# Transformer block with differential attention, a convolution branch and gated feed-forward

A Trainium2 kernel in Tile, and a series of changes to it. Each change is traced through the code, then its result is given.

The kernel builds a list of weight chunks, and `run_chunks` walks it: chunk t is multiplied while later chunks are loaded by DMA, rounded to a `hi` part on ScalarE and split into a `lo` part on VectorE or, for some chunks, by an accumulating DMA. Each product is the sum of `hi*hi`, `lo*hi` and `hi*lo` matmuls accumulated in PSUM. The feed-forward blocks use a seven-product scheme: a chunk of kind "s" (a pair) forms weight sums in a `wt` tile and holds seven rounded operands in a `wh` tile, while "g" and "u" chunks are plain products. Epilogues are generators that `resume()` advances between matmuls, and they also open and close some of the tile pools. Waits between engines and the reuse of slots are derived from the tile accesses; the code decides the order in which instructions are traced.

## The inputs

The reference program's inputs, by name, type and shape:

~~~text
x: float32 [1, 256, 2048]
norm1_g: float32 [1, 2048]
w_in: float32 [1, 2048, 5120]
q_norm_g: float32 [1, 128]
k_norm_g: float32 [1, 128]
lambda_q1: float32 [1, 128]
lambda_k1: float32 [1, 128]
lambda_q2: float32 [1, 128]
lambda_k2: float32 [1, 128]
subln_g: float32 [1, 256]
conv_w: float32 [1, 31, 1, 1024]
conv_b: float32 [1, 1024]
conv_ln_g: float32 [1, 1024]
conv_ln_b: float32 [1, 1024]
w_out: float32 [1, 2048, 2048]
norm2_g: float32 [1, 2048]
w_gate: float32 [1, 2048, 5632]
w_up: float32 [1, 2048, 5632]
w_down: float32 [1, 5632, 2048]
~~~

## The kernel

This version passes the check below. Parts that the changes do not touch are left out, as marked.

~~~python
import math
from collections import deque
from contextlib import ExitStack
import numpy as np
import concourse.bass as bass
import concourse.tile as tile
from concourse import mybir
from concourse.masks import make_identity
from concourse._compat import with_exitstack
F32 = mybir.dt.float32
F32R = mybir.dt.float32r
AF = mybir.ActivationFunctionType
ALU = mybir.AluOpType
AX = mybir.AxisListType
P = 128
D = 2048
S = 256
NM = S // P
CHUNK = 64
H = 4
DH = 128
E = 2 * DH
CC = 1024
NCT = CC // P
W = 31
FF = 5632
KD = D // P
N = 512
LINE = 128
EDGE = 320
EPS = 1e-6
LN_EPS = 1e-5
LAMBDA_INIT = 0.8 - 0.6 * math.exp(0.0)
THETA = 10000.0
MASKED = -1.0e30
ROWS = (("norm1_g", "g1", KD), ("norm2_g", "g2", KD), ("subln_g", "sg", 2),
        ("conv_b", "cb", NCT), ("conv_ln_g", "lg", NCT), ("conv_ln_b", "lb", NCT))
VECS = ("q_norm_g", "k_norm_g", "lambda_q1", "lambda_k1", "lambda_q2", "lambda_k2")
NR = sum(n for _, _, n in ROWS)
AT = {key: sum(n for _, _, n in ROWS[:i]) for i, (_, key, _) in enumerate(ROWS)}
NK = 2
WARM = 17
NARROW = 2
WIDE = 4
XLOADS = {0: range(0, 1), 2: range(1, 2), 4: range(2, 4), 6: range(4, 8), 8: range(8, 12), 10: range(12, 16)}
XSQUARES = 4
XWHOLE = 40
OPENING = 2 * NARROW + WIDE - NARROW + (KD - WIDE) // NK
CONV_TILES = 2
AHEAD = 2
RAW_BUFS = 5
AUX = 4
LAG = (1, 3, 3)
COPY_LAG = 2
HL_BUFS = 3
KTILE_US = 1.335
TAP_US = 0.396
CHAIN_US = 0.127
LO_US = 0.568
FGROUPS = (4, 4, 3)
HK = KD // 2
NS = 4
REST = [k for k in range(KD) if k % HK >= NS]
TWOS = [tuple(REST[i : i + 2]) for i in range(0, len(REST), 2)]
BY_DMA = dict(g=TWOS[:2], u=TWOS[1::2])
ORDER = "sggsggsuusuu"
ORDERS = {0: "gugsgsgsusuu", 1: "gsggsgsuusuu"}
HD = N // P
NDS = (4, 4, 3)
PASS_PAIRS = ((4, 4), (4, 4), (2, 3))
DORDERS = {4: (ORDER, ORDER), 3: ("gguusggsuu", "gsgsgsuuu")}
HD_LAG = 3
DOWN_BY_DMA = {4: (dict(g=(0, 1), u=(1,)),) * 2, 3: (dict(g=(), u=()), dict(g=(0, 1), u=()))}
Q1, Q6, Q7, Q5, Q2, Q4, Q3, QX = range(8)
PRODUCTS = ((Q6, 5, 1), (Q7, 6, 2), (Q5, 4, 3), (Q4, 3, 0), (Q1, 0, 5), (Q2, 1, 6), (Q3, 2, 4))
SUMMED = 4
HI_AHEAD, LO_AHEAD = 3, 2
PAIR_BUFS = 2
SILU_LAG = 1
FIRSTS = [sum(FGROUPS[: g + 1]) for g in range(len(FGROUPS))]
def rope_constants():
    inv = np.float32(THETA) ** (-np.arange(0, DH, 2, dtype=np.float32) / np.float32(DH))
    ang = np.arange(S, dtype=np.float32)[:, None] * inv[None, :].astype(np.float32)
    c, s = np.cos(ang), np.sin(ang)
    return np.ascontiguousarray(
        np.stack([np.concatenate([c, c], -1), np.concatenate([-s, s], -1)], 1).astype(np.float32)
    )
def w_in_columns():
    q, k, v, a, g = (np.arange(1024) + 1024 * i for i in range(5))
    c = CONV_TILES * P
    conv = [part[i : i + c] for i in range(0, CC, c) for part in (g, a)]
    return np.concatenate([*conv, k[:N], q[:N], k[N:], q[N:], v])
@with_exitstack
def tile_block(
    ctx: ExitStack,
    tc: tile.TileContext,
    x, xt, w_in, conv_w, w_out, w_gate, w_up, w_down, gains, vecs, rope, out,
):
    nc = tc.nc
    PSUM = bass.MemoryType.PSUM
    act, dve, pool, pe, sp = nc.scalar, nc.vector, nc.gpsimd, nc.tensor, nc.sync
    const = ctx.enter_context(tc.tile_pool(name="const", bufs=1))
    lhs = ctx.enter_context(tc.tile_pool(name="lhs", bufs=KD // 2))
    wp = ctx.enter_context(tc.tile_pool(name="wp", bufs=4))
    early = ctx.enter_context(tc.tile_pool(name="early", bufs=2))
    prestack, keepstack = ExitStack(), ExitStack()
    ctx.enter_context(tc.tile_pool(name="edge", bufs=1, side="right")).tile([P, EDGE // 4], F32, tag="edge", name="edge")
    keep = keepstack.enter_context(tc.tile_pool(name="keep", bufs=1, side="right"))
    small = keepstack.enter_context(tc.tile_pool(name="small", bufs=4, side="right"))
    pre = prestack.enter_context(tc.tile_pool(name="pre", bufs=2))
    acc_ps = ctx.enter_context(tc.tile_pool(name="acc", bufs=4, space=PSUM))
    aux_ps = ctx.enter_context(tc.tile_pool(name="aux", bufs=AUX, space=PSUM))
    h = [keep.tile([P, D], F32, tag=f"h{m}", name=f"h{m}") for m in range(NM)]
    away = ctx.enter_context(tc.tile_pool(name="away", bufs=1, space=bass.MemoryType.DRAM))
    hd = [away.tile([P, D], F32, tag=f"hd{m}", name=f"hd{m}") for m in range(NM)]
    ident = const.tile([P, P], F32, tag="ident", name="ident")
    make_identity(nc, ident)
    neghalf = const.tile([P, 8], F32, tag="neghalf", name="neghalf")
    pool.memset(neghalf, -0.5)
    def warm_up(n):
        warm = aux_ps.tile([P, N], F32, tag="aux", name="ps_warm")
        for _ in range(n):
            pe.transpose(warm[:, :P], ident, ident)
    warm_up(WARM)
    cols = const.tile([P, NR], F32, tag="cols", name="cols")
    act.dma_start(out=cols, in_=gains)
    act.copy(small.tile([P, 8], F32, tag="rsq", name="first"), neghalf)
    def col(key, k):
        return cols[:, AT[key] + k : AT[key] + k + 1]
    cw = pre.tile([P, LINE * 2], F32, tag="cw", name="cw", bufs=1)[:, : NCT * W].rearrange("p (c w) -> p c w", c=NCT)
    gcs = {}
    neg_lam = const.tile([P, 1], F32, tag="neg_lam", name="neg_lam")
    rt = pre.tile([P, NM, 2, DH], F32, tag="vb", name="rt")
    gb = pre.tile([P, 2, DH], F32, tag="att", name="gb", bufs=4)
    lamv = pre.tile([P, 4, DH], F32, tag="vc", name="lamv")
    def late_loads():
        sp.dma_start(out=cw.rearrange("p c w -> p (c w)"), in_=conv_w)
        for t, v in ((gb, vecs[:2]), (lamv, vecs[2:])):
            sp.dma_start(out=t, in_=v.rearrange("(o v) d -> o v d", o=1).to_broadcast(list(t.shape)))
        for m in range(NM):
            sp.dma_start(out=rt[:, m], in_=rope[m * P : (m + 1) * P])
    def late_constants():
# ... lines 143 to 147 left out
        for i, key in enumerate("qk"):
            for m in range(NM):
                t = pre.tile([P, 2, DH], F32, tag=f"gcs{key}{m}", name=f"gcs{key}{m}", bufs=1)
# ... lines 151 to 154 left out
        lp = pre.tile([P, 2, DH], F32, tag="att", name="lp", bufs=4)
# ... lines 156 to 159 left out
    ls = const.tile([P, 2], F32, tag="ls", name="ls")
    def negative_lambda():
        le = const.tile([P, 2], F32, tag="le", name="le")
        act.activation(le, ls, AF.Exp)
        pool.tensor_tensor(neg_lam, le[:, 1:2], le[:, 0:1], ALU.subtract)
        pool.tensor_scalar(neg_lam, neg_lam, 1.0, -LAMBDA_INIT, ALU.mult, ALU.add)
    def rsqrt_mean(dst, ss, n, eps):
        k = dst.shape[-1]
        t = small.tile([P, 8], F32, tag="rsq", name="rsq")
        pool.tensor_scalar(t[:, :k], ss, 1.0 / n, eps, ALU.mult, ALU.add)
        pool.tensor_tensor(dst, t[:, :k], neghalf[:, :k], ALU.pow)
    halves = {}
    def lhs_pair(pfx, k):
        if k % 2 == 0:
            halves[pfx] = lhs_two(pfx, k)
        return tuple(t[:, k % 2, :] for t in halves[pfx])
    def lhs_two(pfx, k):
        return tuple(lhs.tile([P, 2, S], F32R, tag=f"l{x}", name=f"{pfx}{x}{k}") for x in ("hi", "lo"))
    def split_scaled(pair, src, scale):
        hi, lo = pair
        act.activation(hi, src, AF.Copy, scale=scale)
        dve.scalar_tensor_tensor(lo, src, scale, hi.bitcast(F32), ALU.mult, ALU.subtract)
    running = []
    def start(gen):
        running.append(gen)
    def resume():
        chunks_done[0] += 1
        for g in list(running):
            if next(g, StopIteration) is StopIteration:
                running.remove(g)
    def lag(n):
        for _ in range(n):
            yield
    held = [0]
    def room(n, hold=0):
        while held[0] + n > AUX:
            yield
        held[0] += hold
# ... lines 198 to 200 left out
    def spend(us):
        credit[0] -= us
    def run_side():
        credit[0] = min(credit[0] + KTILE_US, KTILE_US)
        while side and credit[0] > 0:
            side_step()
    def side_step():
        two = side[:2]
        turn[0] += 1
        q = two[turn[0] % len(two)]
        spend(TAP_US if len(two) > 1 else TAP_US + CHAIN_US)
        q.popleft()()
        if not q:
            side.remove(q)
    chunks = []
    before = {}
    def block(w, cols, ks, xs, done=None, bkey=None, first=True, last=True, spare=False, cuts=()):
        ks = list(ks)
        cols = [(cols, N)] if isinstance(cols, int) else cols
# ... lines 220 to 231 left out
    def load_chunk(c):
        view = lambda t: t.rearrange("p (k n) -> p k n", n=c["width"])[:, : c["nk"]]
        c["view"] = view
        if c.get("spare_raw"):
            c["raw"] = view(early.tile([P, 4 * N], F32, tag="wb", name="raw")[:, : NK * N])
        else:
            c["raw"] = view(wp.tile([P, NK * N], F32, tag="raw", name="raw", bufs=RAW_BUFS))
        o = 0
        rows = c["w"].rearrange("(k p) n -> p k n", p=P)
        for col, n in c["cols"]:
            sp.dma_start(out=c["raw"][:, :, o : o + n], in_=rows[:, c["rows"], col : col + n])
            o += n
    def round_chunk(c):
        c["hi"] = c["view"](wp.tile([P, NK * N], F32R, tag="whi", name="whi", bufs=HL_BUFS))
        act.copy(c["hi"], c["raw"])
        if c["by_dma"]:
            c["lo"] = c["view"](wp.tile([P, NK * N], F32R, tag="wlo", name="wlo", bufs=HL_BUFS))
            act.activation(c["lo"], c["raw"], AF.Copy, scale=-1.0)
            pool.dma_start(out=c["lo"], in_=c["raw"].bitcast(F32R), accum_op=ALU.add)
    def split_chunk(c):
        if not c["by_dma"]:
            c["lo"] = c["view"](wp.tile([P, NK * N], F32R, tag="wlo", name="wlo", bufs=HL_BUFS))
            dve.tensor_tensor(c["lo"], c["raw"], c["hi"].bitcast(F32), ALU.subtract)
            spend(LO_US * c["nk"] * c["width"] / N)
    def operand(xs, k):
        while (pair := xs(k)) is None:
            while side:
                side_step()
            resume()
        return pair
    accs = {}
    def multiply(c):
        hi, lo = c["hi"], c["lo"]
        key = c["bkey"]
        if c["first"]:
            if c["spare"]:
# ... lines 268 to 270 left out
                accs[key] = [aux_ps.tile([P, N], F32, tag="aux", name="acc") for _ in range(NM)]
            else:
                accs[key] = [acc_ps.tile([P, N], F32, tag="acc", name="acc") for _ in range(NM)]
# ... lines 274 to 276 left out
        def first_half(m, j):
            ms = slice(m * P, (m + 1) * P)
            xhi, xlo = operand(c["xs"], c["k0"] + j)
            pe.matmul(ps[m], xhi[:, ms], hi[:, j, :], start=c["first"] and j == 0, stop=False)
            pe.matmul(ps[m], xlo[:, ms], hi[:, j, :], start=False, stop=False)
        def second_half(m, j):
            ms = slice(m * P, (m + 1) * P)
            xhi, _ = operand(c["xs"], c["k0"] + j)
            pe.matmul(ps[m], xhi[:, ms], lo[:, j, :], start=False, stop=c["last"] and j == nk - 1)
        if c is chunks[-1]:
            for m in range(NM):
                for half in (first_half, second_half):
                    for j in range(nk):
                        half(m, j)
        else:
            for j in range(nk):
                for m in range(NM):
                    first_half(m, j)
            resume()
            run_side()
            for m in range(NM):
                for j in range(nk):
                    second_half(m, j)
        resume()
        run_side()
        if c["done"]:
            start(c["done"](ps))
    def multiply_wide(c):
# ... lines 305 to 307 left out
        for ps, ms, cs in outs:
            pe.matmul(ps, xhi[:, ms], c["hi"][:, 0, cs], start=False, stop=False)
            pe.matmul(ps, xlo[:, ms], c["hi"][:, 0, cs], start=False, stop=False)
        resume()
        run_side()
        for ps, ms, cs in outs:
            pe.matmul(ps, xhi[:, ms], c["lo"][:, 0, cs], start=False, stop=False)
        resume()
        run_side()
    def run_chunks():
        n = len(chunks)
        i = j = 0
        pairs = [k for k in range(n) if chunks[k].get("kind") == "s"]
        raws = [k for k in range(n) if chunks[k].get("kind") != "s" and not chunks[k].get("spare_raw")]
        loaded, split = set(), set()
        def load(k):
            if k not in loaded:
                loaded.add(k)
                if k in before:
                    before[k]()
                chunks[k]["load" if chunks[k].get("kind") != "s" else "fetch"](chunks[k])
        def split_next():
            chunks[j]["split"](chunks[j])
            split.add(j)
        ahead = [[k for k in which if k >= pairs[2]] for which in (raws, pairs)]
        place = [{k: a for a, k in enumerate(which)} for which in (raws, pairs)]
        def freed(side, t):
            which, bufs = ((raws, RAW_BUFS), (pairs, PAIR_BUFS))[side]
            if not ahead[side] or pairs[2] - 1 not in loaded:
                return None
            k = which[place[side][ahead[side][0]] - bufs]
            return k if k in split and (t >= k or not chunks[k]["by_dma"]) else None
        def load_freed(t):
            while True:
                ready = [(k, side) for side in range(2) if (k := freed(side, t)) is not None]
                if not ready:
                    return
                load(ahead[min(ready)[1]].pop(0))
        for t in range(n):
            hi_lead, lo_lead = lead(t)
            while j < min(i, t + 1 + lo_lead):
                split_next()
                j += 1
            load_freed(t)
            while i < min(n, t + 1 + hi_lead):
                load(i)
                for which in ahead:
                    if i in which:
                        which.remove(i)
                chunks[i]["round"](chunks[i])
                i += 1
                if hi_lead == lo_lead:
                    split_next()
                    j += 1
            while j < min(n, t + 1 + lo_lead):
                split_next()
                j += 1
            load_freed(t)
            chunks[t]["multiply"](chunks[t])
            if chunks[t].get("prompt") and chunks[t]["done"]:
                resume()
        while running:
            resume()
    xT = {}
    rstd1s = const.tile([P, NM], F32, tag="rstd1", name="rstd1")
    rstd1 = [rstd1s[:, m : m + 1] for m in range(NM)]
    eps1s = const.tile([P, NM], F32, tag="eps1", name="eps1")
    eps1 = [eps1s[:, m : m + 1] for m in range(NM)]
    def square_sum(src, accum, **kw):
        junk = keep.tile([P, N], F32, tag="junk", name="junk")
        act.activation(junk[:, : src.shape[-1]], src, AF.Square, accum_out=accum, **kw)
    qkT = {key: pre.tile([P, 2 * H, S], F32, tag=f"{key}T", name=f"{key}T", bufs=1) for key in "qk"}
    def x_load(ks):
        half = qkT["qk"[ks[0] // 8]]
        sp.dma_start(out=half[:, ks[0] % 8 : ks[-1] % 8 + 1, :], in_=xt[:, ks[0] : ks[-1] + 1, :])
    def x_split(ks):
        for k in ks:
            xT[k] = lhs_pair("x", k)
            split_scaled(xT[k], qkT["qk"[k // 8]][:, k % 8, :], col("g1", k))
    def x_square(n):
        part = lambda i: qkT["qk"[i // 2]][:, i % 2 * XSQUARES : (i % 2 + 1) * XSQUARES, :]
        act.activation(part(n), part(n), AF.Square)
        if n:
            dve.tensor_tensor(part(0), part(0), part(n), ALU.add)
    def x_norm():
        for n in range(KD // XSQUARES):
            while len(xT) < (n + 1) * XSQUARES:
                yield
            x_square(n)
# ... lines 397 to 402 left out
        ps = aux_ps.tile([P, N], F32, tag="aux", name="ps_n")
# ... lines 404 to 406 left out
        ss = small.tile([P, NM], F32, tag="ss1", name="ss1")
        act.copy(ss, ps[:, :NM])
        act.activation(small.tile([P, 8], F32, tag="first", name="first"), neghalf, AF.Sigmoid)
# ... lines 410 to 415 left out
    NB = N // P
    HN = N // 2
    UP = NB * (S + W - 1)
    upad = [pre.tile([P, -(-UP // LINE) * LINE], F32, tag=f"upad{b}", name=f"upad{b}", bufs=1)[:, :UP].rearrange(
# ... lines 420 to 422 left out
    y = pre.tile([P, NCT, S], F32, tag="y", name="y", bufs=1)
    def glu_done(c0, nct, ps):
# ... lines 425 to 429 left out
        for m in range(NM):
            sig.append(pre.tile([P, HN], F32, tag="p1", name="sig"))
# ... lines 432 to 434 left out
        for m in range(NM):
            u = pre.tile([P, HN], F32, tag="wt", name="u", bufs=4)
# ... lines 437 to 443 left out
        pt = aux_ps.tile([P, 2, S], F32, tag="aux", name="ps_u")
# ... lines 445 to 454 left out
    def tap(k, ct):
        src = upad[ct // NB][:, ct % NB, k : k + S]
        wk = cw[:, ct, k : k + 1]
        dve.scalar_tensor_tensor(y[:, ct, :], src, wk, y[:, ct, :], ALU.mult, ALU.add)
        if k == W - 1:
            tapped[ct // NB] += 1
            if tapped[ct // NB] == NB:
                start(conv_back(ct // NB))
    tapped = [0, 0]
    ytok = {}
    stats = [small.tile([P, 2, dve.BN_STATS_DIM], F32, tag=f"stats{m}", name=f"stats{m}", bufs=1) for m in range(NM)]
    mixc = {}
    mixa = {}
    def conv_back(b):
# ... lines 469 to 471 left out
        for m in range(NM):
            pt = aux_ps.tile([P, N], F32, tag="aux", name="ps_y")
# ... lines 474 to 489 left out
        act.activation(small.tile([P, 8], F32, tag="rsq", name="first"), neghalf, AF.Silu)
        mv = small.tile([P, NM, 2], F32, tag="mv", name="mv")
        for m in range(NM):
            dve.bn_aggr(mv[:, m, :], stats[m].rearrange("p a b -> p (a b)"))
        lnr = small.tile([P, NM], F32, tag="lnr", name="lnr")
        rsqrt_mean(lnr, mv[:, :, 1], 1.0, LN_EPS)
        lnb = small.tile([P, NM], F32, tag="lnb", name="lnb")
# ... lines 497 to 504 left out
        for b in range(2):
            for t in range(NB // 2):
                yield from room(1)
                pt = aux_ps.tile([P, 2, S], F32, tag="aux", name="ps_ln")
# ... lines 509 to 512 left out
                for j in range(2):
                    ct = b * NB + 2 * t + j
                    z = pre.tile([P, S], F32, tag="p1", name="z")
                    act.activation(z, pt[:, j, :], AF.Silu, bias=col("lb", ct), scale=col("lg", ct))
                    hi = keep.tile([P, S], F32R, tag="mchi", name=f"mchi{ct}", bufs=NCT)
                    lo = keep.tile([P, S], F32R, tag="mclo", name=f"mclo{ct}", bufs=NCT)
# ... lines 519 to 523 left out
    v_sb = [pre.tile([P, H * E], F32, tag=f"v{m}", name=f"v{m}", bufs=1) for m in range(NM)]
# ... lines 525 to 538 left out
    def qk_rows(key, b, m, ps):
        G = N // DH
        spend(1.65)
        ss = small.tile([P, G], F32, tag="ssq", name="ssq")
        for j in range(G):
            square_sum(ps[:, j * DH : (j + 1) * DH], ss[:, j : j + 1], scale=DH ** -0.5)
        f = small.tile([P, G], F32, tag="f" + key, name="f" + key, bufs=4)
# ... lines 546 to 550 left out
        t1 = pre.tile([P, G, DH], F32, tag="vb", name="t1")
        t2 = pre.tile([P, G, DH], F32, tag="vc", name="t2")
# ... lines 553 to 566 left out
        pt = aux_ps.tile([P, G, P], F32, tag="aux", name="ps_qk")
# ... lines 568 to 575 left out
    eps_s = small.tile([P, H, NM], F32, tag="eps_s", name="eps_s", bufs=1)
    def attend_scores(hd):
# ... lines 578 to 580 left out
        for m in range(NM):
            L = (m + 1) * P
            sc = aux_ps.tile([P, 2, S], F32, tag="aux", name="ps_s")
# ... lines 584 to 590 left out
        for m in range(NM):
            L = (m + 1) * P
            sc = scs[m]
            dve.memset(sc[:CHUNK, :, L - CHUNK : L], MASKED)
            nmx = small.tile([P, 2], F32, tag="nmx", name="nmx")
# ... lines 596 to 602 left out
        for m in range(NM):
            L = (m + 1) * P
            pr = pre.tile([P, 2, S], F32, tag="pr", name="pr", bufs=4)
            sm = small.tile([P, 2], F32, tag="sm", name="sm")
# ... lines 607 to 614 left out
        for m in range(NM):
            L = (m + 1) * P
            r = small.tile([P, 1], F32, tag="r", name="r")
            c = small.tile([P, 1], F32, tag="a1", name="c")
            dve.reciprocal(r, sms[m][:, 1:2])
            dve.scalar_tensor_tensor(c, sms[m][:, 0:1], neg_lam, r, ALU.mult, ALU.mult)
            wt = pre.tile([P, S], F32, tag="wt", name="wt", bufs=4)
# ... lines 622 to 628 left out
        pt = aux_ps.tile([P, 3, P], F32, tag="aux", name="ps_wt")
# ... lines 630 to 635 left out
    def v_done(b, ps):
        yield
        for m in range(NM):
            act.activation(v_sb[m][:, b * N : (b + 1) * N], ps[m], AF.Copy, scale=rstd1[m])
        yield
        for hd in (2 * b, 2 * b + 1):
            start(attend_values(hd))
            yield
    def attend_values(hd):
# ... lines 645 to 649 left out
        o = aux_ps.tile([P, NM, E], F32, tag="aux", name="ps_o")
# ... lines 651 to 655 left out
        ss = small.tile([P, NM], F32, tag="sso", name="sso")
        for m in range(NM):
            square_sum(o[:, m, :], ss[:, m : m + 1], scale=E ** -0.5)
        r = small.tile([P, NM], F32, tag="ro", name="ro")
# ... lines 660 to 662 left out
        for m in range(NM):
            at_ = pre.tile([P, E], F32, tag="att", name="att", bufs=4)
# ... lines 665 to 669 left out
        pt = aux_ps.tile([P, 2, S], F32, tag="aux", name="ps_at")
# ... lines 671 to 673 left out
        for e in range(2):
            mixa[2 * hd + e] = lhs_pair("a", 2 * hd + e) if hd >= 2 else tuple(
                keep.tile([P, S], F32R, tag=t, name=t, bufs=4) for t in ("mahi", "malo"))
# ... lines 677 to 681 left out
    ss2 = [const.tile([P, 4], F32, tag=f"ss2_{m}", name=f"ss2_{m}") for m in range(NM)]
    rstd2s = const.tile([P, NM], F32, tag="rstd2", name="rstd2")
    rstd2 = [rstd2s[:, m : m + 1] for m in range(NM)]
    def h_squares(n, cs):
        for m in range(NM):
            square_sum(h[m][:, cs], ss2[m][:, n : n + 1])
            pool.dma_start(out=hd[m][:, cs], in_=h[m][:, cs])
    def out_done(n, ps):
        if not n:
            prestack.close()
            ffn["pool"] = fp = ctx.enter_context(tc.tile_pool(name="ffn", bufs=1))
            ffn["rows"] = fp.tile([P, 2, NS, S], F32, tag="wh", name="hn", bufs=2)
            for t in ("chi", "clo"):
                ffn[t] = fp.tile([P, len(REST), S], F32R, tag=t, name=t)
# ... lines 696 to 700 left out
        if n == D // N - 1:
            h_squares(n, cs)
            yield
            ss = small.tile([P, NM], F32, tag="ssh", name="ssh")
# ... lines 705 to 709 left out
        for t in range(0, N // P, 2):
            k = n * (N // P) + t
            yield from room(1)
            pt = aux_ps.tile([P, 2, S], F32, tag="aux", name="ps_h")
# ... lines 714 to 716 left out
            if k % HK < NS:
                rows = ffn["rows"][:, k // HK, k % HK : k % HK + 2, :]
                for i in range(2):
                    act.activation(rows[:, i, :], pt[:, i, :], AF.Copy, scale=col("g2", k + i))
            else:
                a = REST.index(k)
                hi, lo = (ffn[x][:, a : a + 2, :] for x in ("chi", "clo"))
                for i in range(2):
                    act.activation(hi[:, i, :], pt[:, i, :], AF.Copy, scale=col("g2", k + i))
                for i in range(2):
                    dve.scalar_tensor_tensor(lo[:, i, :], pt[:, i, :], col("g2", k + i), hi[:, i, :].bitcast(F32),
                                             ALU.mult, ALU.subtract)
                    plain[k + i] = (hi[:, i, :], lo[:, i, :])
            yield
# ... lines 731 to 733 left out
            yield
            start(make_forms())
        if n == D // N - 1:
            yield
            yield
            keepstack.close()
            ffn["late"] = ctx.enter_context(tc.tile_pool(name="late", bufs=1, side="right"))
    ffn = {}
    plain = {}
    actT = {}
    def transposed(j, aa):
        last = j + 1 in FIRSTS and NDS[group_of(j)[0]] < HD
        b = j - group_of(j)[1]
        for t in range(N // P // 2):
            pool_, tag = (acc_ps, "acc") if last else (aux_ps, "aux")
            pt = pool_.tile([P, 2, S], F32, tag=tag, name="ps_a")
# ... lines 750 to 755 left out
            if b < 2 and 2 * t < nd:
                if not b and not t:
                    raw_act[g] = ffn["late"].tile([P, 2, nd, S], F32, tag="draw", name="raw_act")
                end = min(2 * t + 2, nd)
                act.copy(raw_act[g][:, b, 2 * t : end, :], pt[:, : end - 2 * t])
                if 2 * t + 2 <= PASS_PAIRS[g][0]:
                    yield from lag(3 if last else 6)
                if b and end == nd:
                    start(make_down_forms(g))
                if 2 * t + 2 <= PASS_PAIRS[g][0]:
                    continue
            hi, lo = lhs_two("a", j * (N // P) + 2 * t)
            act.copy(hi, pt)
            yield from lag(1 if last else 2)
            dve.tensor_tensor(lo, pt, hi.bitcast(F32), ALU.subtract)
            for i in range(2):
                actT[j * (N // P) + 2 * t + i] = (hi[:, i, :], lo[:, i, :])
            yield from lag(1 if last else 3 if closing(j) else 4)
    def closing(j):
        return j + 1 in FIRSTS and NDS[group_of(j)[0]] == HD
    def group_of(j):
        j0 = 0
        for g, nb in enumerate(FGROUPS):
            if j < j0 + nb:
                return g, j0
            j0 += nb
    raw_act = {}
    down_forms = {}
    def make_down_forms(g):
# ... lines 785 to 789 left out
        one = lambda tag, dt, name: lhs.tile([P, 4, P], dt, tag=tag, name=name)[:, :nd]
# ... lines 791 to 802 left out
        hs = ffn["late"].tile([P, 2, nd, P], F32R, tag="dhs", name="dhs")
# ... lines 804 to 815 left out
        ls = ffn["late"].tile([P, 4, nd, P], F32R, tag="draw", name="dls")
# ... lines 817 to 824 left out
    def make_forms():
        fp = ffn["pool"]
        rows = ffn["rows"]
        a11, a21 = (rows[:, 0, :, m * P : (m + 1) * P] for m in range(NM))
        a12, a22 = (rows[:, 1, :, m * P : (m + 1) * P] for m in range(NM))
        fhi = fp.tile([P, 7, NS, P], F32R, tag="fhi", name="fhi")
        flo = fp.tile([P, 7, NS, P], F32R, tag="flo", name="flo")
        f = fp.tile([P, 7, NS, P], F32, tag="wh", name="sums", bufs=2)
        dve.scalar_tensor_tensor(f[:, 4], a21, -1.0, a22, ALU.mult, ALU.subtract)
        dve.scalar_tensor_tensor(f[:, 5], f[:, 4], -1.0, a11, ALU.mult, ALU.subtract)
        act.copy(fhi[:, 0], a11)
        act.copy(fhi[:, 1], a12)
        act.activation(fhi[:, 3], a22, AF.Copy, scale=-1.0)
        yield
        dve.tensor_tensor(f[:, 6], a11, a21, ALU.subtract)
        dve.tensor_tensor(f[:, 2], a12, f[:, 5], ALU.subtract)
        yield
        act.copy(fhi[:, 4:7], f[:, 4:7])
        act.copy(fhi[:, 2], f[:, 2])
        for i, a in ((0, a11), (1, a12)):
            dve.tensor_tensor(flo[:, i], a, fhi[:, i].bitcast(F32), ALU.subtract)
        yield
        dve.scalar_tensor_tensor(flo[:, 3], a22, -1.0, fhi[:, 3].bitcast(F32), ALU.mult, ALU.subtract)
        dve.tensor_tensor(flo[:, 2], f[:, 2], fhi[:, 2].bitcast(F32), ALU.subtract)
        yield
        dve.tensor_tensor(flo[:, 4:7], f[:, 4:7], fhi[:, 4:7].bitcast(F32), ALU.subtract)
        forms.update(pair={f: (fhi[:, f], flo[:, f]) for f in range(7)})
    def load_pair(c):
        c["b"] = early.tile([P, 4, N], F32, tag="wb", name="wb")
        for i, kind in enumerate("ug"):
            w, col = c["from"][kind]
            sp.dma_start(out=c["b"][:, 2 * i : 2 * i + 2, :],
                         in_=w.rearrange("(k p) n -> p k n", p=P)[:, c["rows"], col : col + N])
    def round_pair(c):
        fp = ffn["pool"]
        while "pair" not in forms or "late" not in ffn:
            resume()
        b = c["b"]
        c["rounded"] = True
        c["hi"] = fp.tile([P, 7, N], F32R, tag="wh", name="wh", bufs=2)
        act.copy(c["hi"][:, SUMMED:], b[:, 1:])
        if "t" not in c:
            first_sums(c, dve)
    def first_sums(c, engine):
        b = c["b"]
        c["t"] = t = ffn["pool"].tile([P, 4, N], F32, tag="wt", name="wt")
        engine.tensor_tensor(t[:, 2:4], b[:, 1:3], b[:, 0:1].to_broadcast([P, 2, N]), ALU.subtract)
    def last_sums(c, engine):
        b, t = c["b"], c["t"]
        yield engine.tensor_tensor(t[:, 1], b[:, 1], t[:, 3], ALU.add)
        yield engine.tensor_tensor(t[:, 0], t[:, 1], b[:, 3], ALU.subtract)
    def sums_aside():
        pairs = [c for c in chunks if c.get("kind") == "s"]
        n = next((n for n, c in enumerate(pairs) if not c.get("rounded")), None)
        if n and "b" in pairs[n] and "lo" in pairs[n - 1]:
            c = pairs[n]
            first_sums(c, pool)
            c["summed"] = len(list(last_sums(c, pool)))
    def split_pair(c):
        hi, b, t = c["hi"], c["b"], c["t"]
        lob = ffn["late"].tile([P, 7 - SUMMED, N], F32R, tag="wlb", name="wlb", bufs=2)
        lot = ffn["late"].tile([P, SUMMED, N], F32R, tag="wlt", name="wlt", bufs=2)
        sums = iter(()) if c.get("summed") else last_sums(c, dve)
        def rest(lo, raw, h):
            dve.tensor_tensor(lo, raw, h.bitcast(F32), ALU.subtract)
        act.copy(hi[:, 2:SUMMED], t[:, 2:])
        rest(lob[:, :1], b[:, 1:2], hi[:, SUMMED : SUMMED + 1])
        next(sums, None)
        rest(lob[:, 1:], b[:, 2:], hi[:, SUMMED + 1 :])
        next(sums, None)
        act.copy(hi[:, :2], t[:, :2])
        rest(lot[:, 2:], t[:, 2:], hi[:, 2:SUMMED])
        rest(lot[:, :2], t[:, :2], hi[:, :2])
        c["lo"] = [lot[:, i] for i in range(SUMMED)] + [lob[:, i] for i in range(7 - SUMMED)]
    def sum_bank(c, i):
        sums = c["sums"]
        if i not in sums:
            tag, pool_ = ("acc", acc_ps) if (i < 4) != c["swap"] else ("aux", aux_ps)
            sums[i] = pool_.tile([P, N], F32, tag=tag, name=f"q{i}")
        return sums[i]
    def multiply_pair(c):
        while (fs := c["pairs"]()) is None or len(plain) < len(REST):
            resume()
        for n, (q, f, w) in enumerate(PRODUCTS):
            hi, lo = (x[:, c["p"], :] for x in fs[f])
            ps = sum_bank(c, q)
            first, last = c["first"].get(q), c["last"].get(q)
            pe.matmul(ps, hi, c["hi"][:, w], start=bool(first), stop=False)
            pe.matmul(ps, lo, c["hi"][:, w], start=False, stop=False)
            pe.matmul(ps, hi, c["lo"][w], start=False, stop=bool(last))
            if n in (1, 3, 5):
                resume()
        resume()
        if c["done"]:
            start(c["done"](c["sums"]))
    def multiply_two(c):
        hi, lo = c["hi"], c["lo"]
        qs = (Q3, QX) if c["kind"] == "u" else (Q2, Q4)
        xs = []
        for k in c["ks"]:
            while (x := c["plain"](k)) is None:
                resume()
            xs.append(x)
        def first_half(m):
            ms = slice(m * P, (m + 1) * P)
            ps = sum_bank(c, qs[m])
            pe.matmul(ps, xs[i][0][:, ms], hi[:, i, :], start=i == 0 and bool(c["first"].get(qs[m])), stop=False)
            pe.matmul(ps, xs[i][1][:, ms], hi[:, i, :], start=False, stop=False)
        def second_half(m):
            ms = slice(m * P, (m + 1) * P)
            for i in range(2):
                pe.matmul(sum_bank(c, qs[m]), xs[i][0][:, ms], lo[:, i, :], start=False,
                          stop=i == 1 and bool(c["last"].get(qs[m])))
        if c is chunks[-1]:
# ... lines 939 to 942 left out
            for a in range(0, N, N // 2):
                cs = slice(a, a + N // 2)
                ps = acc_ps.tile([P, N], F32, tag="acc", name=f"qe{a}")[:, : N // 2]
# ... lines 946 to 952 left out
        else:
            for i in range(2):
                for m in range(NM):
                    first_half(m)
            resume()
            for m in range(NM):
                second_half(m)
        resume()
        if c["done"]:
            start(c["done"](c["sums"]))
    def fast_block(order, pairs, twos, sources, operands, half, whole, by_dma=dict(g=(), u=()), swap=False):
        units, sums = [], {}
        left = dict(s=list(pairs), g=list(twos), u=list(twos))
        for kind in order:
            what = left[kind].pop(0)
            c = dict(kind=kind, sums=sums, swap=swap, done=None, first={}, last={}, rows=what["rows"], **operands)
            if kind == "s":
                c.update(p=what["p"], fetch=load_pair, by_dma=False, round=round_pair, split=split_pair, multiply=multiply_pair,
                         uses=[q for q, _, _ in PRODUCTS])
                c["from"] = sources
            else:
                w, col = sources[kind]
                c.update(ks=what["ks"], w=w, nk=2, width=N, cols=[(col, N)], by_dma=what["k"] in by_dma[kind],
                         load=load_chunk, round=round_chunk, split=split_chunk, multiply=multiply_two,
                         uses=(Q3, QX) if kind == "u" else (Q2, Q4))
            units.append(c)
        assert not any(left.values())
        for q in range(8):
            users = [c for c in units if q in c["uses"]]
            users[0]["first"][q] = users[-1]["last"][q] = True
        [c for c in units if c["kind"] != "u"][-1]["done"] = half
        units[-1].update(done=whole, prompt=True)
        chunks.extend(units)
    def gate_up_block(j):
        fast_block(ORDERS.get(j, ORDER), [dict(p=p, rows=slice(p, p + HK + 1, HK)) for p in range(NS)],
                   [dict(ks=ks, rows=slice(ks[0], ks[1] + 1, ks[1] - ks[0]), k=ks) for ks in TWOS],
                   dict(g=(w_gate, j * N), u=(w_up, j * N)),
                   dict(pairs=lambda: forms.get("pair"), plain=plain.get),
                   products_done, lambda sums: block_done(j, sums),
                   BY_DMA if j > 1 and j not in FIRSTS else dict(g=(), u=BY_DMA["u"] if j else ()), swap=not j)
    def down_pass(g, j0, nb):
        k0 = j0 * HD
        for i, order in enumerate(DORDERS[nb]):
            nd = PASS_PAIRS[g][i]
            ks = [k for k in range(nb * HD) if k >= 2 * HD or k % HD >= nd]
            twos = [dict(ks=(k0 + a, k0 + b), rows=slice(k0 + a, k0 + b + 1, b - a), k=i)
                    for i, (a, b) in enumerate(zip(ks[::2], ks[1::2]))]
            n = 2 * i
            end = {}
            fast_block(order, [dict(p=p, rows=slice(k0 + p, k0 + p + HD + 1, HD)) for p in range(nd)], twos,
                       dict(g=(w_down, n * N), u=(w_down, (n + 1) * N)),
                       dict(pairs=lambda: down_forms.get(g), plain=actT.get),
                       lambda sums, n=n, end=end: down_half(g, n, sums, end),
                       lambda sums, n=n, end=end: down_whole(g, n, sums, end), DOWN_BY_DMA[nb][i])
    halfway = {}
    def bank_sums(q):
        w1, u2, u3, w4 = (ffn["late"].tile([P, N], F32, tag=f"sum{i}", name=f"sum{i}") for i in range(4))
        act.copy(w1, q[Q1])
        yield
        dve.tensor_tensor(u2, q[Q6], w1, ALU.add)
        dve.tensor_tensor(w1, q[Q2], w1, ALU.add)
        dve.tensor_tensor(u3, q[Q7], u2, ALU.add)
        dve.tensor_tensor(u2, q[Q5], u2, ALU.add)
        dve.tensor_tensor(w4, q[Q5], u3, ALU.add)
        dve.tensor_tensor(u3, q[Q4], u3, ALU.add)
        sums_aside()
        return (w1, u3), (u2, w4)
    def products_done(q):
        g, u = yield from bank_sums(q)
        halfway.update(u=u)
        yield from lag(SILU_LAG)
        for m, t in enumerate(g):
            act.activation(t, t, AF.Silu, scale=rstd2[m])
            act.activation(t, t, AF.Copy, scale=rstd2[m])
        halfway.update(g=g)
    def block_done(j, q):
        while "u" not in halfway:
            yield
        u = halfway.pop("u")
        for m, i in enumerate((Q3, QX)):
            dve.tensor_tensor(u[m], q[i], u[m], ALU.add)
        while "g" not in halfway:
            yield
        g = halfway.pop("g")
        for m in range(NM):
            dve.tensor_tensor(u[m], u[m], g[m], ALU.mult)
        yield from lag(6 if closing(j) else 4)
        yield from transposed(j, u)
    hend = []
    def at_end(g, n):
        return g == len(FGROUPS) - 1 and n + 2 == D // N
    def fetch_end():
        t = ffn["pool"].tile([P, 7, NS, P], F32, tag="fhi", name="hend")
        t = t.rearrange("p a b c -> p (a b c)")
        for m in range(NM):
            hend.append(t[:, m * 2 * N : (m + 1) * 2 * N])
        for a in range(0, 2 * N, N):
            for m in range(NM):
                sp.dma_start(out=hend[m][:, a : a + N], in_=hd[m][:, D - 2 * N + a : D - N + a])
# ... lines 1052 to 1123 left out
    def last_row_but_one(q):
        yield
        dve.tensor_tensor(hend[1][:, N:], hend[1][:, N:], q[QX], ALU.add)
# ... lines 1127 to 1132 left out
    def opening(i):
        def begin():
            if i in XLOADS:
                x_load(XLOADS[i])
            x_split([k for k in chunks[i]["ks"] if k not in xT])
            if not i:
                start(x_norm())
            if i == OPENING - 1:
                start(late_constants())
        return begin
    def x_whole():
        for m in range(NM):
            for a in range(0, D, D // 2):
                sp.dma_start(out=h[m][:, a : a + D // 2], in_=x[m * P : (m + 1) * P, a : a + D // 2])
# ... lines 1147 to 1150 left out
_FLAT = {"x": (S, D), "xt": None, "w_in": (D, 5120), "conv_w": (W, CC), "w_out": (D, D), "w_gate": (D, FF),
         "w_up": (D, FF), "w_down": (FF, D)}
def kernel(**inputs):
# ... lines 1154 to 1164 left out
    for name, a in given.items():
        a = np.ascontiguousarray(a)
        arrays[f"in_{name}_dram"] = a
        args.append(nc.dram_tensor(f"in_{name}_dram", a.shape, mybir.dt.from_np(a.dtype), kind="ExternalInput").ap())
    args.append(nc.dram_tensor("out_0_dram", (S, D), F32, kind="ExternalOutput").ap())
# ... lines 1170 to 1174 left out
~~~

## The check

Each version is built for the chip and then run in the instruction-level simulator with its race detector on. The run must end, and the outputs must be finite and agree with the reference within bounds. A version can fail by a data race (a PSUM bank conflict among them), a semaphore race, a deadlock, NaN or inf, wrong values, a read of memory that it has not written, or a refusal by the build. The simulator fills memory that was never written with NaN and refuses most reads of bytes that still belong to an earlier tile. Tile gives a tile its slot at its first write; tiles of one tag take their slots in the order in which the code first writes them, while other ready work may be reordered; a deadlock over slots is found when the kernel is built.

## Change 1, to the kernel above

This one passes the check and is taken as given; some later changes start from it.

~~~diff
--- before.py
+++ after.py
@@ -64,7 +64,7 @@
 TWOS = [tuple(REST[i : i + 2]) for i in range(0, len(REST), 2)]
 BY_DMA = dict(g=TWOS[:2], u=TWOS[1::2])
 ORDER = "sggsggsuusuu"
-ORDERS = {0: "gugsgsgsusuu", 1: "gsggsgsuusuu"}
+ORDERS = {0: "gugusgsgssuu", 1: "gsggsgsuusuu"}
 HD = N // P
 NDS = (4, 4, 3)
 PASS_PAIRS = ((4, 4), (4, 4), (2, 3))
@@ -76,6 +76,7 @@
 SUMMED = 4
 HI_AHEAD, LO_AHEAD = 3, 2
 PAIR_BUFS = 2
+PAIRS_AHEAD = 5
 SILU_LAG = 1
 FIRSTS = [sum(FGROUPS[: g + 1]) for g in range(len(FGROUPS))]
 def rope_constants():
@@ -319,7 +320,8 @@
         i = j = 0
         pairs = [k for k in range(n) if chunks[k].get("kind") == "s"]
         raws = [k for k in range(n) if chunks[k].get("kind") != "s" and not chunks[k].get("spare_raw")]
-        loaded, split = set(), set()
+        loaded, split, unfinished = set(), set(), []
+        first = min(k for k in range(n) if "kind" in chunks[k])
         def load(k):
             if k not in loaded:
                 loaded.add(k)
@@ -329,6 +331,8 @@
         def split_next():
             chunks[j]["split"](chunks[j])
             split.add(j)
+            if chunks[j].get("kind") == "s":
+                unfinished.append(chunks[j])
         ahead = [[k for k in which if k >= pairs[2]] for which in (raws, pairs)]
         place = [{k: a for a, k in enumerate(which)} for which in (raws, pairs)]
         def freed(side, t):
@@ -337,6 +341,9 @@
                 return None
             k = which[place[side][ahead[side][0]] - bufs]
             return k if k in split and (t >= k or not chunks[k]["by_dma"]) else None
+        def finish():
+            while unfinished:
+                finish_pair(unfinished.pop(0))
         def load_freed(t):
             while True:
                 ready = [(k, side) for side in range(2) if (k := freed(side, t)) is not None]
@@ -354,6 +361,8 @@
                 for which in ahead:
                     if i in which:
                         which.remove(i)
+                if chunks[i].get("kind") == "s":
+                    finish()
                 chunks[i]["round"](chunks[i])
                 i += 1
                 if hi_lead == lo_lead:
@@ -362,7 +371,11 @@
             while j < min(n, t + 1 + lo_lead):
                 split_next()
                 j += 1
+            finish()
             load_freed(t)
+            if t == first - PAIRS_AHEAD:
+                for k in pairs[:PAIR_BUFS]:
+                    load(k)
             chunks[t]["multiply"](chunks[t])
             if chunks[t].get("prompt") and chunks[t]["done"]:
                 resume()
@@ -734,10 +747,8 @@
             yield
             start(make_forms())
         if n == D // N - 1:
-            yield
-            yield
             keepstack.close()
-            ffn["late"] = ctx.enter_context(tc.tile_pool(name="late", bufs=1, side="right"))
+            ffn["late"] = ctx.enter_context(tc.tile_pool(name="late", bufs=1, side="right", reuse_waits="tile"))
     ffn = {}
     plain = {}
     actT = {}
@@ -857,7 +868,7 @@
                          in_=w.rearrange("(k p) n -> p k n", p=P)[:, c["rows"], col : col + N])
     def round_pair(c):
         fp = ffn["pool"]
-        while "pair" not in forms or "late" not in ffn:
+        while "pair" not in forms:
             resume()
         b = c["b"]
         c["rounded"] = True
@@ -876,26 +887,32 @@
     def sums_aside():
         pairs = [c for c in chunks if c.get("kind") == "s"]
         n = next((n for n, c in enumerate(pairs) if not c.get("rounded")), None)
-        if n and "b" in pairs[n] and "lo" in pairs[n - 1]:
+        if n and "b" in pairs[n] and "finished" in pairs[n - 1]:
             c = pairs[n]
             first_sums(c, pool)
             c["summed"] = len(list(last_sums(c, pool)))
     def split_pair(c):
+        while "late" not in ffn:
+            resume()
         hi, b, t = c["hi"], c["b"], c["t"]
         lob = ffn["late"].tile([P, 7 - SUMMED, N], F32R, tag="wlb", name="wlb", bufs=2)
         lot = ffn["late"].tile([P, SUMMED, N], F32R, tag="wlt", name="wlt", bufs=2)
         sums = iter(()) if c.get("summed") else last_sums(c, dve)
-        def rest(lo, raw, h):
-            dve.tensor_tensor(lo, raw, h.bitcast(F32), ALU.subtract)
         act.copy(hi[:, 2:SUMMED], t[:, 2:])
         rest(lob[:, :1], b[:, 1:2], hi[:, SUMMED : SUMMED + 1])
         next(sums, None)
         rest(lob[:, 1:], b[:, 2:], hi[:, SUMMED + 1 :])
         next(sums, None)
-        act.copy(hi[:, :2], t[:, :2])
         rest(lot[:, 2:], t[:, 2:], hi[:, 2:SUMMED])
-        rest(lot[:, :2], t[:, :2], hi[:, :2])
+        c["lot"] = lot
         c["lo"] = [lot[:, i] for i in range(SUMMED)] + [lob[:, i] for i in range(7 - SUMMED)]
+    def finish_pair(c):
+        hi, t = c["hi"][:, :2], c["t"][:, :2]
+        act.copy(hi, t)
+        rest(c["lot"][:, :2], t, hi)
+        c["finished"] = True
+    def rest(lo, raw, h):
+        dve.tensor_tensor(lo, raw, h.bitcast(F32), ALU.subtract)
     def sum_bank(c, i):
         sums = c["sums"]
         if i not in sums:
@@ -989,7 +1006,8 @@
                    dict(g=(w_gate, j * N), u=(w_up, j * N)),
                    dict(pairs=lambda: forms.get("pair"), plain=plain.get),
                    products_done, lambda sums: block_done(j, sums),
-                   BY_DMA if j > 1 and j not in FIRSTS else dict(g=(), u=BY_DMA["u"] if j else ()), swap=not j)
+                   BY_DMA if j > 1 and j not in FIRSTS else dict(g=(), u=BY_DMA["u"]) if j else
+                   dict(g=TWOS[2:], u=TWOS[2:3]), swap=not j)
     def down_pass(g, j0, nb):
         k0 = j0 * HD
         for i, order in enumerate(DORDERS[nb]):
@@ -1010,10 +1028,10 @@
         act.copy(w1, q[Q1])
         yield
         dve.tensor_tensor(u2, q[Q6], w1, ALU.add)
+        dve.tensor_tensor(u3, q[Q7], u2, ALU.add)
         dve.tensor_tensor(w1, q[Q2], w1, ALU.add)
-        dve.tensor_tensor(u3, q[Q7], u2, ALU.add)
+        dve.tensor_tensor(w4, q[Q5], u3, ALU.add)
         dve.tensor_tensor(u2, q[Q5], u2, ALU.add)
-        dve.tensor_tensor(w4, q[Q5], u3, ALU.add)
         dve.tensor_tensor(u3, q[Q4], u3, ALU.add)
         sums_aside()
         return (w1, u3), (u2, w4)
~~~

## Change 2, on top of change 1

~~~diff
--- before.py
+++ after.py
@@ -320,7 +320,7 @@
         i = j = 0
         pairs = [k for k in range(n) if chunks[k].get("kind") == "s"]
         raws = [k for k in range(n) if chunks[k].get("kind") != "s" and not chunks[k].get("spare_raw")]
-        loaded, split, unfinished = set(), set(), []
+        loaded, split = set(), set()
         first = min(k for k in range(n) if "kind" in chunks[k])
         def load(k):
             if k not in loaded:
@@ -331,8 +331,6 @@
         def split_next():
             chunks[j]["split"](chunks[j])
             split.add(j)
-            if chunks[j].get("kind") == "s":
-                unfinished.append(chunks[j])
         ahead = [[k for k in which if k >= pairs[2]] for which in (raws, pairs)]
         place = [{k: a for a, k in enumerate(which)} for which in (raws, pairs)]
         def freed(side, t):
@@ -341,9 +339,6 @@
                 return None
             k = which[place[side][ahead[side][0]] - bufs]
             return k if k in split and (t >= k or not chunks[k]["by_dma"]) else None
-        def finish():
-            while unfinished:
-                finish_pair(unfinished.pop(0))
         def load_freed(t):
             while True:
                 ready = [(k, side) for side in range(2) if (k := freed(side, t)) is not None]
@@ -361,9 +356,8 @@
                 for which in ahead:
                     if i in which:
                         which.remove(i)
-                if chunks[i].get("kind") == "s":
-                    finish()
-                chunks[i]["round"](chunks[i])
+                if not chunks[i].get("rounded"):
+                    chunks[i]["round"](chunks[i])
                 i += 1
                 if hi_lead == lo_lead:
                     split_next()
@@ -371,11 +365,12 @@
             while j < min(n, t + 1 + lo_lead):
                 split_next()
                 j += 1
-            finish()
             load_freed(t)
             if t == first - PAIRS_AHEAD:
                 for k in pairs[:PAIR_BUFS]:
                     load(k)
+            if t == first - 1:
+                chunks[pairs[0]]["round"](chunks[pairs[0]])
             chunks[t]["multiply"](chunks[t])
             if chunks[t].get("prompt") and chunks[t]["done"]:
                 resume()
@@ -873,44 +868,32 @@
         b = c["b"]
         c["rounded"] = True
         c["hi"] = fp.tile([P, 7, N], F32R, tag="wh", name="wh", bufs=2)
-        act.copy(c["hi"][:, SUMMED:], b[:, 1:])
         if "t" not in c:
             first_sums(c, dve)
+        act.copy(c["hi"][:, SUMMED:], b[:, 1:])
     def first_sums(c, engine):
         b = c["b"]
         c["t"] = t = ffn["pool"].tile([P, 4, N], F32, tag="wt", name="wt")
         engine.tensor_tensor(t[:, 2:4], b[:, 1:3], b[:, 0:1].to_broadcast([P, 2, N]), ALU.subtract)
-    def last_sums(c, engine):
-        b, t = c["b"], c["t"]
-        yield engine.tensor_tensor(t[:, 1], b[:, 1], t[:, 3], ALU.add)
-        yield engine.tensor_tensor(t[:, 0], t[:, 1], b[:, 3], ALU.subtract)
+        engine.tensor_tensor(t[:, 1], b[:, 1], t[:, 3], ALU.add)
+        engine.tensor_tensor(t[:, 0], t[:, 1], b[:, 3], ALU.subtract)
     def sums_aside():
         pairs = [c for c in chunks if c.get("kind") == "s"]
         n = next((n for n, c in enumerate(pairs) if not c.get("rounded")), None)
-        if n and "b" in pairs[n] and "finished" in pairs[n - 1]:
-            c = pairs[n]
-            first_sums(c, pool)
-            c["summed"] = len(list(last_sums(c, pool)))
+        if n and "b" in pairs[n] and "lo" in pairs[n - 1]:
+            first_sums(pairs[n], pool)
     def split_pair(c):
         while "late" not in ffn:
             resume()
         hi, b, t = c["hi"], c["b"], c["t"]
         lob = ffn["late"].tile([P, 7 - SUMMED, N], F32R, tag="wlb", name="wlb", bufs=2)
         lot = ffn["late"].tile([P, SUMMED, N], F32R, tag="wlt", name="wlt", bufs=2)
-        sums = iter(()) if c.get("summed") else last_sums(c, dve)
-        act.copy(hi[:, 2:SUMMED], t[:, 2:])
-        rest(lob[:, :1], b[:, 1:2], hi[:, SUMMED : SUMMED + 1])
-        next(sums, None)
-        rest(lob[:, 1:], b[:, 2:], hi[:, SUMMED + 1 :])
-        next(sums, None)
-        rest(lot[:, 2:], t[:, 2:], hi[:, 2:SUMMED])
-        c["lot"] = lot
+        for i in (2, 0):
+            act.copy(hi[:, i : i + 2], t[:, i : i + 2])
+        rest(lob, b[:, 1:], hi[:, SUMMED:])
+        for i in (2, 0):
+            rest(lot[:, i : i + 2], t[:, i : i + 2], hi[:, i : i + 2])
         c["lo"] = [lot[:, i] for i in range(SUMMED)] + [lob[:, i] for i in range(7 - SUMMED)]
-    def finish_pair(c):
-        hi, t = c["hi"][:, :2], c["t"][:, :2]
-        act.copy(hi, t)
-        rest(c["lot"][:, :2], t, hi)
-        c["finished"] = True
     def rest(lo, raw, h):
         dve.tensor_tensor(lo, raw, h.bitcast(F32), ALU.subtract)
     def sum_bank(c, i):
~~~

The change folds `finish_pair` back into `split_pair`, computes all four sums in `first_sums`, and rounds the first pair before the chunk at `first - 1` is multiplied. Two things are to be checked: whether `forms["pair"]` can be set by `resume()` alone when that early `round_pair` waits for it, and whether every read of one pair's `t` is issued before `first_sums` writes the next `wt` tile.

`make_forms` takes its input from `ffn["rows"]`, which `out_done` fills where `k % HK < NS`: k of 0 to 3 and 8 to 11, column blocks n = 0 and n = 2. `start(make_forms())` stands in a block of its own, whose condition is not printed, ahead of `if n == D // N - 1:`. Nothing it needs comes from the chunk at `first - 1`, which is still to be multiplied. Its four `yield`s are passed by plain `resume()` calls, and `round_pair` no longer asks for `late`. The wait ends, with `c["b"]` present since `first - 5`.

`first_sums` now writes all four rows of `t`, and the readers of `t` outside it are the two copies and two `rest` calls in `split_pair`. With `HI_AHEAD, LO_AHEAD = 3, 2`, iteration t splits chunk t + 2 before it rounds t + 3, so positions 8 and 9 of block 0 keep that order as well. `sums_aside` requires `"lo"`, which `split_pair` sets after its last read. The early tile is the first of tag `wt`, and the `rounded` test keeps the loop from rounding that pair again.

Verdict: it passes the check.

Result: the version passed the check.

## Change 3, on top of change 2

~~~diff
--- before.py
+++ after.py
@@ -366,11 +366,6 @@
                 split_next()
                 j += 1
             load_freed(t)
-            if t == first - PAIRS_AHEAD:
-                for k in pairs[:PAIR_BUFS]:
-                    load(k)
-            if t == first - 1:
-                chunks[pairs[0]]["round"](chunks[pairs[0]])
             chunks[t]["multiply"](chunks[t])
             if chunks[t].get("prompt") and chunks[t]["done"]:
                 resume()
~~~

The change removes from `run_chunks` the early loads of the first `PAIR_BUFS` pairs and the early rounding of `pairs[0]`. Two things are to be checked: whether the ordinary loop loads and rounds each of those pairs before `split_pair` and `multiply_pair` use it, and whether the resulting order of first writes to `wb`, `wh` and `wt` lets every slot be released in time.

The loop calls `load(i)` for every chunk, and `round` unless `rounded` is set. With `HI_AHEAD, LO_AHEAD = 3, 2`, position 4 of block 0 is loaded and rounded in iteration `first + 1`, split in `first + 2` and multiplied in `first + 4`; position 6 follows two iterations later. Both have `b`, `hi` and `t` before `split_pair` reads them.

Pairs stand at positions 4, 6, 8 and 9. A `wb` tile is read last in `split_pair`, `freed` demands that the pair two back is in `split`, and the loop's own `load(i)` comes after that split too, so its load follows those reads. For `wt`, iteration `first + 6` splits position 8 before it rounds position 9, so the only slot's readers come first.

Tag `wh` has two slots, and position 9 is rounded before position 6 is multiplied, so its `act.copy` waits for those matmuls. They need `hi` and `lo`, issued by iteration `first + 4`, and banks already open: Q2 and Q4 from the "g" chunks, Q3 from the "u" chunks, the rest from position 4. Nothing behind the copy is required, so the slot is released.

Verdict: it passes the check.

Result: the version passed the check.

## Change 4, on top of change 2

~~~diff
--- before.py
+++ after.py
@@ -989,8 +989,7 @@
                    dict(g=(w_gate, j * N), u=(w_up, j * N)),
                    dict(pairs=lambda: forms.get("pair"), plain=plain.get),
                    products_done, lambda sums: block_done(j, sums),
-                   BY_DMA if j > 1 and j not in FIRSTS else dict(g=(), u=BY_DMA["u"]) if j else
-                   dict(g=TWOS[2:], u=TWOS[2:3]), swap=not j)
+                   BY_DMA if j > 1 and j not in FIRSTS else dict(g=(), u=BY_DMA["u"] if j else ()), swap=not j)
     def down_pass(g, j0, nb):
         k0 = j0 * HD
         for i, order in enumerate(DORDERS[nb]):
@@ -1011,10 +1010,10 @@
         act.copy(w1, q[Q1])
         yield
         dve.tensor_tensor(u2, q[Q6], w1, ALU.add)
+        dve.tensor_tensor(w1, q[Q2], w1, ALU.add)
         dve.tensor_tensor(u3, q[Q7], u2, ALU.add)
-        dve.tensor_tensor(w1, q[Q2], w1, ALU.add)
+        dve.tensor_tensor(u2, q[Q5], u2, ALU.add)
         dve.tensor_tensor(w4, q[Q5], u3, ALU.add)
-        dve.tensor_tensor(u2, q[Q5], u2, ALU.add)
         dve.tensor_tensor(u3, q[Q4], u3, ALU.add)
         sums_aside()
         return (w1, u3), (u2, w4)
~~~

The change makes block 0 compute every `lo` in `split_chunk` instead of partly by accumulating DMA, and reorders four additions in `bank_sums`. Two things are to be checked: whether the `wlo` and `raw` slots are still written and released in a workable order through block 0, and whether each addition reads `w1`, `u2` and `u3` at the value its sum needs, before they are overwritten.

For j = 0 the argument becomes `dict(g=(), u=())`, so `round_chunk` writes only `whi`, and `split_chunk` forms each `lo` on VectorE. Chunk k is split in iteration k - 2. The `wlo` tile three uses back belongs to position k - 3 or earlier, whose multiply was issued in iteration k - 3 or earlier, so three slots suffice. `raw` is now read last in `split_chunk`, and `freed` returns a chunk without `by_dma` once it is in `split`. In iteration `first + 4`, positions 10, 11, 12 and 14 take the slots of 1, 2, 3 and 5, all split by then.

`w1` starts as Q1. `u2` reads it, and then `w1` adds Q2 to itself. `u3` reads `u2` while it is Q1 + Q6, and only afterwards does `u2` add Q5. `w4` reads `u3` before `u3` adds Q4. The four results are the same sums as in the version it starts from. Each addition has one PSUM input, within the limit of one that the Trainium skill ("PSUM — Partial Sum Buffer") gives for VectorE, and the tile accesses yield the waits between them.

Verdict: it passes the check.

Result: the version passed the check.

## Change 5, on top of change 1

~~~diff
--- before.py
+++ after.py
@@ -1006,8 +1006,7 @@
                    dict(g=(w_gate, j * N), u=(w_up, j * N)),
                    dict(pairs=lambda: forms.get("pair"), plain=plain.get),
                    products_done, lambda sums: block_done(j, sums),
-                   BY_DMA if j > 1 and j not in FIRSTS else dict(g=(), u=BY_DMA["u"]) if j else
-                   dict(g=TWOS[2:], u=TWOS[2:3]), swap=not j)
+                   BY_DMA if j > 1 and j not in FIRSTS else dict(g=(), u=BY_DMA["u"] if j else ()), swap=not j)
     def down_pass(g, j0, nb):
         k0 = j0 * HD
         for i, order in enumerate(DORDERS[nb]):
@@ -1028,10 +1027,10 @@
         act.copy(w1, q[Q1])
         yield
         dve.tensor_tensor(u2, q[Q6], w1, ALU.add)
+        dve.tensor_tensor(w1, q[Q2], w1, ALU.add)
         dve.tensor_tensor(u3, q[Q7], u2, ALU.add)
-        dve.tensor_tensor(w1, q[Q2], w1, ALU.add)
+        dve.tensor_tensor(u2, q[Q5], u2, ALU.add)
         dve.tensor_tensor(w4, q[Q5], u3, ALU.add)
-        dve.tensor_tensor(u2, q[Q5], u2, ALU.add)
         dve.tensor_tensor(u3, q[Q4], u3, ALU.add)
         sums_aside()
         return (w1, u3), (u2, w4)
~~~

The change has block 0 form every `lo` in `split_chunk` rather than some by accumulating DMA, and changes the order of the additions in `bank_sums`. Two things are to be checked: whether the `wlo` and `raw` slots are written and released in a workable order with block 0's early pair loads, and whether `u2`, `u3` and `w1` hold the intended partial sum at each read.

Block 0 now gets `dict(g=(), u=())`. A "g" or "u" chunk k has its `wlo` tile first written by `split_chunk` in iteration k - 2, in chunk order. With `HL_BUFS` of 3 the slot comes from position k - 3 or earlier, already multiplied in code order. In block 1 a `by_dma` chunk writes `wlo` at rounding, in iteration k - 3, where the first `while` has just split k - 1, so the order of the tag holds. Block 0's `raw` tiles are freed by the split alone: positions 10, 11, 12 and 14 follow the splits of 1, 2, 3 and 5. The early pairs use tag `wb` of pool `early` and are not in `raws`, so they take none of these slots.

In `bank_sums`, `u2` takes Q6 + Q1 before `w1` gains Q2. `u3` then reads that `u2` and adds Q7. Only afterwards does `u2` gain Q5, and `w4` reads `u3` before Q4 is added to it. Every overwrite follows the last read of the old value, and `(w1, u3), (u2, w4)` hold the four required sums.

Verdict: it passes the check.

Result: the version passed the check.
